# FFN weight splitting: low parts of the last two units of each block made by a negated ScalarE copy and an accumulating GpSimd DMA, with new semaphore counts

A Trainium2 kernel in raw Bass, reviewed for correctness before it was run.

## The reference

~~~python
import jax, jax.numpy as jnp
from jax import lax
import numpy as np
D_MODEL = 2048
BATCH = 1
SEQ = 256
DEPTH = 1
CHUNK = 64
EPS = 1e-6
RET_HEADS = 8
RET_QK_DIM = D_MODEL // 16
RET_V_DIM = D_MODEL // 8
RET_QK_WIDTH = RET_HEADS * RET_QK_DIM
RET_V_WIDTH = RET_HEADS * RET_V_DIM
ROPE_BASE = 10000.0
ATT_HEAD_DIM = 64
ATT_Q_HEADS = D_MODEL // ATT_HEAD_DIM
ATT_KV_HEADS = ATT_Q_HEADS // 8
ATT_Q_WIDTH = ATT_Q_HEADS * ATT_HEAD_DIM
ATT_KV_WIDTH = ATT_KV_HEADS * ATT_HEAD_DIM
ATT_WINDOW = 128
WIN_CHUNKS = ATT_WINDOW // CHUNK
SPLITS = (RET_QK_WIDTH, RET_QK_WIDTH, RET_V_WIDTH, RET_V_WIDTH, ATT_Q_WIDTH, ATT_KV_WIDTH, ATT_KV_WIDTH)
IN_WIDTH = sum(SPLITS)
N_BRANCHES = 2
D_FF = 4 * D_MODEL
kernel_name = "hybrid_retention_swa_sink_gated_block"
def rms_norm(x, g):
    xf = x.astype(jnp.float32)
    y = xf * lax.rsqrt(jnp.mean(xf * xf, axis=-1, keepdims=True) + EPS)
    return (y * g.astype(jnp.float32)).astype(x.dtype)
def rotary(t, pos):
    half = t.shape[-1] // 2
    inv = ROPE_BASE ** (-jnp.arange(half, dtype=jnp.float32) / half)
    ang = pos[:, None] * inv[None, :]
    cos = jnp.cos(ang)[None, :, None, :]
    sin = jnp.sin(ang)[None, :, None, :]
    tf = t.astype(jnp.float32)
    t1, t2 = tf[..., :half], tf[..., half:]
    return jnp.concatenate([t1 * cos - t2 * sin, t1 * sin + t2 * cos], axis=-1)
def retention_chunkwise(q, k, v):
    b, s, h, dk = q.shape
    dv = v.shape[-1]
    nc = s // CHUNK
    log_gamma = jnp.log1p(-jnp.exp2(-5.0 - jnp.arange(h, dtype=jnp.float32)))
    qc = q.astype(jnp.float32).reshape(b, nc, CHUNK, h, dk)
    kc = (k.astype(jnp.float32) * dk ** -0.5).reshape(b, nc, CHUNK, h, dk)
    vc = v.astype(jnp.float32).reshape(b, nc, CHUNK, h, dv)
    pos = jnp.arange(CHUNK, dtype=jnp.float32)
    intra_decay = jnp.exp(log_gamma[:, None, None] * jnp.abs(pos[:, None] - pos[None, :]))
    scores = jnp.einsum('bnihd,bnjhd->bnhij', qc, kc) * intra_decay
    intra = jnp.einsum('bnhij,bnjhe->bnihe', scores, vc)
    k_decay = jnp.exp(log_gamma[:, None] * (CHUNK - 1 - pos)[None, :])
    kv = jnp.einsum('bnjhd,hj,bnjhe->nbhde', kc, k_decay, vc)
    chunk_decay = jnp.exp(log_gamma * CHUNK)[:, None, None]
    def step(state, kv_n):
        return state * chunk_decay + kv_n, state
    init = jnp.zeros((b, h, dk, dv), jnp.float32)
    _, states = lax.scan(step, init, kv)
    q_decay = jnp.exp(log_gamma[:, None] * (pos + 1.0)[None, :])
    inter = jnp.einsum('bnihd,hi,nbhde->bnihe', qc, q_decay, states)
    return (intra + inter).reshape(b, s, h, dv)
def sliding_window_gqa_sinks(q, k, v, sinks):
    b, s, hq, dh = q.shape
    hkv = k.shape[2]
    g = hq // hkv
    nc = s // CHUNK
    prev = WIN_CHUNKS - 1
    qc = q.reshape(b, nc, CHUNK, hkv, g, dh)
    def windows(t):
        tp = jnp.pad(t.reshape(b, nc, CHUNK, hkv, dh), ((0, 0), (prev, 0), (0, 0), (0, 0), (0, 0)))
        return jnp.concatenate([tp[:, i:i + nc] for i in range(WIN_CHUNKS)], axis=2)
    kw, vw = windows(k), windows(v)
    logits = jnp.einsum('bnqhgd,bnkhd->bhgnqk', qc, kw).astype(jnp.float32) * (dh ** -0.5)
    key_chunk = jnp.arange(nc)[:, None] - prev + jnp.arange(WIN_CHUNKS * CHUNK)[None, :] // CHUNK
    valid = (key_chunk >= 0)[:, None, :]
    logits = jnp.where(valid, logits, -jnp.inf)
    sink = sinks.astype(jnp.float32).reshape(hkv, g)[None, :, :, None, None, None]
    m = jnp.maximum(jnp.max(logits, axis=-1, keepdims=True), sink)
    p = jnp.exp(logits - m)
    p = p / (jnp.sum(p, axis=-1, keepdims=True) + jnp.exp(sink - m))
    out = jnp.einsum('bhgnqk,bnkhd->bnqhgd', p.astype(v.dtype), vw)
    return out.reshape(b, s, hq * dh)
def setup_inputs(seed: int = 0) -> dict:
    key = jax.random.key(seed)
    ks = jax.random.split(key, 14)
    f32 = jnp.float32
    def w(k, shape, fan_in):
        return jax.random.normal(k, shape, f32) * (fan_in ** -0.5)
    def gain(k, shape):
        return 1.0 + 0.02 * jax.random.normal(k, shape, f32)
    return {
        "x": jax.random.normal(ks[0], (BATCH, SEQ, D_MODEL), f32),
        "norm_mix_g": gain(ks[1], (DEPTH, D_MODEL)),
        "w_in": w(ks[2], (DEPTH, D_MODEL, IN_WIDTH), D_MODEL),
        "ret_norm_g": gain(ks[3], (DEPTH, RET_V_WIDTH)),
        "attn_sinks": 0.5 * jax.random.normal(ks[4], (DEPTH, ATT_Q_HEADS), f32),
        "w_ret_branch": w(ks[5], (DEPTH, RET_V_WIDTH, D_MODEL), RET_V_WIDTH),
        "w_attn_branch": w(ks[6], (DEPTH, ATT_Q_WIDTH, D_MODEL), ATT_Q_WIDTH),
        "w_gate": w(ks[7], (DEPTH, D_MODEL, N_BRANCHES * D_MODEL), D_MODEL),
        "w_out": w(ks[8], (DEPTH, D_MODEL, D_MODEL), D_MODEL),
        "norm_ffn_g": gain(ks[9], (DEPTH, D_MODEL)),
        "w_up": w(ks[10], (DEPTH, D_MODEL, D_FF), D_MODEL),
        "w_down": w(ks[11], (DEPTH, D_FF, D_MODEL), D_FF),
        "norm_final_g": gain(ks[12], (D_MODEL,)),
    }
def reference(x, norm_mix_g, w_in, ret_norm_g, attn_sinks, w_ret_branch, w_attn_branch,
              w_gate, w_out, norm_ffn_g, w_up, w_down, norm_final_g):
    b, s, _ = x.shape
    pos = jnp.arange(s, dtype=jnp.float32)
    offsets = np.cumsum(SPLITS)[:-1].tolist()
    for l in range(DEPTH):
        h = rms_norm(x, norm_mix_g[l])
        proj = jnp.einsum('bsd,de->bse', h, w_in[l])
        rq, rk, rv, rg, aq, ak, av = jnp.split(proj, offsets, axis=-1)
        rq = rotary(rq.reshape(b, s, RET_HEADS, RET_QK_DIM), pos)
        rk = rotary(rk.reshape(b, s, RET_HEADS, RET_QK_DIM), pos)
        ret = retention_chunkwise(rq, rk, rv.reshape(b, s, RET_HEADS, RET_V_DIM))
        ret = ret * lax.rsqrt(jnp.mean(ret * ret, axis=-1, keepdims=True) + EPS)
        ret = ret.reshape(b, s, RET_V_WIDTH) * ret_norm_g[l].astype(jnp.float32)
        ret = (jax.nn.silu(rg.astype(jnp.float32)) * ret).astype(x.dtype)
        y_ret = jnp.einsum('bse,ed->bsd', ret, w_ret_branch[l])
        att = sliding_window_gqa_sinks(aq.reshape(b, s, ATT_Q_HEADS, ATT_HEAD_DIM),
                                       ak.reshape(b, s, ATT_KV_HEADS, ATT_HEAD_DIM),
                                       av.reshape(b, s, ATT_KV_HEADS, ATT_HEAD_DIM),
                                       attn_sinks[l])
        y_att = jnp.einsum('bse,ed->bsd', att, w_attn_branch[l])
        gates = jax.nn.sigmoid(jnp.einsum('bsd,de->bse', h, w_gate[l]).astype(jnp.float32))
        g_ret, g_att = jnp.split(gates, N_BRANCHES, axis=-1)
        merged = (g_ret * y_ret.astype(jnp.float32) + g_att * y_att.astype(jnp.float32)).astype(x.dtype)
        x = x + jnp.einsum('bsd,de->bse', merged, w_out[l])
        h2 = rms_norm(x, norm_ffn_g[l])
        u = jnp.square(jax.nn.relu(jnp.einsum('bsd,df->bsf', h2, w_up[l])))
        x = x + jnp.einsum('bsf,fd->bsd', u, w_down[l])
    return rms_norm(x, norm_final_g)
_drawn_inputs = setup_inputs
def setup_inputs(seed=0):
    import zlib
    import numpy as np
    out = dict(_drawn_inputs(seed))
    spreads = {}
    factors = {'norm_mix_g': 3.837,
     'ret_norm_g': 22.49,
     'attn_sinks': 195.07,
     'norm_ffn_g': 11.478,
     'norm_final_g': 24.535}
    for name, (base, spread) in spreads.items():
        noise = np.random.default_rng([zlib.crc32(name.encode()), seed]).standard_normal(out[name].shape)
        drawn = base * np.exp(spread * noise) if base else spread * noise
        out[name] = __import__('jax').numpy.asarray(drawn.astype(out[name].dtype))
    for name, factor in factors.items():
        out[name] = (out[name] * factor).astype(out[name].dtype)
    return out
~~~

## The kernel before

This version passed the check below.

Parts that the change does not touch are left out, as marked.

~~~python
import concourse.bass as bass
from concourse import mybir
from contextlib import ExitStack
import numpy as np
P = 128
D = 2048
S = 256
TILES = S // P
COLS = 512
KCH = D // P
UNITS = 8
UCH = KCH // UNITS
SQ = 32
LOADS = 4
GROUPS = D // COLS
GCH = COLS // P
EPS = 1e-6
CHUNK = 64
NCHUNK = S // CHUNK
RET_HEADS = 8
RET_QK = D // 16
RET_V = D // 8
ATT_D = 64
KV_HEADS = 4
RET_COLS = S + (S - P)
ATT_SCALE = ATT_D ** -0.5
OFF_RQK = 0
OFF_RV = 2 * RET_HEADS * RET_QK
OFF_RG = OFF_RV + D
OFF_AQ = OFF_RG + D
OFF_AKV = OFF_AQ + D
SMALL = P + 2 * TILES * (RET_QK // 2) + 4 * KCH
KEYS = [(0, CHUNK, 0), (0, 2 * CHUNK, 0), (CHUNK, 2 * CHUNK, 1), (2 * CHUNK, 2 * CHUNK, 2)]
class Block:
    def __init__(self, first, step=0, j=0):
        self.number = j * step + first
        self.parity = first % 2
        self.turn = j * (step // 2) + first // 2
        self.reused = first >= 2
        self.very_first = first == 0
    def unit(self, u):
        return self.number * UNITS + (u + 1)
def later(n):
    return not (type(n) is int and n == 0)
class Steps:
    def __init__(self, sem):
        self.sem, self.base, self.here, self.total = sem, 0, 0, 0
    def step(self, instruction):
        instruction.then_inc(self.sem, 1)
        self.here += 1
        self.total += 1
    def wait(self, engine):
        engine.wait_ge(self.sem, self.base + self.here)
    def enter_loop(self, j, first, per):
        self.before, self.base, self.here = self.total, j * per + (self.total - first * per), 0
    def leave_loop(self, turns, per):
        assert self.here == per, (self.here, per)
        self.total = self.before + turns * per
        self.base, self.here = self.total, 0
LAST = 68
ACT_COLS, DVE_COLS = 768, 640
WARM_UP = 16
OWN_STAGE1, OWN_STAGE2, OWN_STAGE3, OWN_STAGE4 = 18, 1, 1, 1
def build(nc, x, x_t, w_in, w_ret, w_att, w_gate, w_out, w_up, w_down, g_fin,
          small_c, decay_c, out):
    f32, f32r = mybir.dt.float32, mybir.dt.float32r
    ALU, ACT, AX = mybir.AluOpType, mybir.ActivationFunctionType, mybir.AxisListType
    ds = bass.ds
    ctx = ExitStack()
    with ctx:
        here = [(nc.sbuf_base + 63) // 64 * 64]
        def place(name, shape, dt, at=None):
            size = int(np.prod(shape[1:])) * 4
            if at is None:
                at = here[0]
                here[0] += (size + 31) // 32 * 32
            return nc.alloc_sbuf_tensor_at(name, shape, dt, offset=at)
        def sem(name):
            return ctx.enter_context(nc.semaphore(name))
        K = 1024
        at_a = here[0]
        ta_hi = place("ta_hi", [P, KCH, S], f32r)
        ta_lo = place("ta_lo", [P, KCH, S], f32r)
        at_b = here[0]
        tb_hi = place("tb_hi", [P, KCH, S], f32r)
# ... lines 86 to 121 left out
        sums = place("sums", [P, 4], f32)
        den = place("den", [P, 4], f32)
        rden = place("rden", [P, 4], f32)
        assert here[0] <= nc.sbuf_usable_end, here[0]
        xin = place("xin", [P, TILES, D], f32, at_b)
        xt = place("xt", [P, KCH, S], f32, at_b + 16 * K)
        junk = place("junk", [P, D], f32, at_c + 24 * K)
        qkT = place("qkT", [P, 2 * RET_HEADS, S], f32, at_c)
        qbd = place("qbd", [P, 4, NCHUNK, P], f32, at_c + 16 * K)
        decay = place("decay", [P, RET_HEADS, RET_COLS], f32, at_c + 16 * K)
        ptr = place("ptr", [P, 2, RET_COLS], f32, at_c + 28 * K)
        final = place("final", [P, TILES, D], f32, at_c)
        kT = place("kT", [P, KV_HEADS, S], f32, at_m)
        vwin = place("vwin", [P, 3, KV_HEADS, P], f32, at_m + 4 * K)
        prob = place("prob", [P, 4, P], f32, at_m + 10 * K)
        probT = place("probT", [P, 4, P], f32, at_m + 12 * K)
        acc = [ctx.enter_context(nc.psum_tensor(f"acc{i}", [P, TILES, COLS], f32)) for i in range(2)]
        tps = ctx.enter_context(nc.psum_tensor("tps", [P, GCH, S], f32))
        sps = ctx.enter_context(nc.psum_tensor("sps", [P, 4, P], f32))
        pps = ctx.enter_context(nc.psum_tensor("pps", [P, 4, P], f32))
        flat = "p a b -> p (a b)"
        rs_ps = [sps[:].rearrange(flat), pps[:].rearrange(flat)]
        out_ps = tps[:].rearrange("p (i t) e -> p i t e", t=TILES)
        raw_full = [sem(f"raw_full{s}") for s in range(LOADS)]
        hi_ready, lo_ready, unit_done = sem("hi_ready"), sem("lo_ready"), sem("unit_done")
        evacuated = [sem("evacuated0"), sem("evacuated1")]
        xt_full = [sem(f"xt_full{u}") for u in range(UNITS)]
        first_full, x_full = sem("first_full"), sem("x_full")
        xt_gained, xt_hi = sem("xt_gained"), sem("xt_hi")
        warm = sem("warm")
        const_full, fin_full = sem("const_full"), sem("fin_full")
        decay_full = sem("decay_full")
        xres_full = [sem(f"xres_full{j}") for j in range(GROUPS)]
        r_full, r_placed = sem("r_full"), sem("r_placed")
        turned_1 = sem("turned_1")
        t_full, t_free = sem("t_full"), sem("t_free")
        ret_full, ret_read = sem("ret_full"), sem("ret_read")
        t_hi = sem("t_hi")
# ... lines 160 to 175 left out
        T_K, T_Q = 0, 1
# ... lines 177 to 182 left out
        def last_slot(part, u):
            ring = (whi, wlo)[part]
            return ring[:, u * UCH:(u + 1) * UCH, :] if u < UNITS // 2 else spare[part][:, u * UCH - KCH // 2:(u + 1) * UCH - KCH // 2, :]
        turned = buf[1][:].rearrange("p t (m n) -> p (t m) n", n=S)
        def gained(u):
            return buf[2 + u % 2][:, 0, :].rearrange("p (k n) -> p k n", n=S)
        block = ctx.enter_context(nc.Block())
        @block.sync
        def _(sp):
            def load(B, src, s):
                src = src.rearrange("(k p) n -> p k n", p=P)
                sp.lower_ap_dma(src)
                if not B.very_first:
                    sp.wait_ge(lo_ready, B.number * UNITS + (2 * s + 2 - UNITS))
                sp.dma_start(raw[:, GCH * s:GCH * (s + 1), :],
                             src).then_inc(raw_full[s], 16)
            def load_block(B, w, col, row=0):
                for s in range(LOADS):
                    load(B, w[ds(row + s * 512, 512), ds(col, COLS)], s)
            def load_xt(u):
                ch = slice(u * UCH, (u + 1) * UCH)
                sp.dma_start(xt[:, ch, :], x_t[:, ch, :]).then_inc(xt_full[u], 16)
            load_xt(0)
            w = w_in[0:COLS, OFF_AKV:OFF_AKV + COLS].rearrange("(k p) n -> p k n", p=P)
            sp.dma_start(raw[:, 0:UCH, :], w[:, 0:UCH, :]).then_inc(first_full, 16)
            load_xt(1)
            sp.dma_start(raw[:, UCH:GCH, :], w[:, UCH:GCH, :]).then_inc(raw_full[0], 16)
            for s in range(1, LOADS):
                load_xt(2 * s)
                load(Block(0), w_in[s * 512:(s + 1) * 512, OFF_AKV:OFF_AKV + COLS], s)
                load_xt(2 * s + 1)
            for s in range(2):
                load(Block(1), w_in[s * 512:(s + 1) * 512, OFF_AQ:OFF_AQ + COLS], s)
            sp.dma_start(xin[:], x.rearrange("(t p) n -> p t n", p=P)).then_inc(x_full, 16)
            for s in range(2, LOADS):
                load(Block(1), w_in[s * 512:(s + 1) * 512, OFF_AQ:OFF_AQ + COLS], s)
            load_block(Block(2), w_in, OFF_RQK)
# ... lines 220 to 234 left out
            with sp.Fori(1, 4) as j:
                stage2(j)
            sp.wait_ge(s_full, 16)
            sp.dma_start(decay[:], decay_c).then_inc(decay_full, 16)
            stage3(0)
            with sp.Fori(1, 4) as j:
                stage3(j)
            sp.dma_start(gfin[:], g_fin.partition_broadcast(P)).then_inc(fin_full, 16)
            stage4(0)
            with sp.Fori(1, 4) as j:
                stage4(j)
            for j in range(GROUPS):
                if j == GROUPS - 1:
                    load_block(Block(B5), w_out, 0)
                sp.wait_ge(m_ready, j + 1)
                sp.dma_start(mix[:, :, j * COLS:(j + 1) * COLS],
                             x[:, j * COLS:(j + 1) * COLS].rearrange("(t p) n -> p t n", p=P)).then_inc(xres_full[j], 16)
# ... lines 252 to 258 left out
            stage6(0)
            with sp.Fori(1, 4) as q:
                stage6(q)
            for t in range(TILES):
                for h in range(2):
                    cols = slice(ACT_COLS + h * DVE_COLS, ACT_COLS + (h + 1) * DVE_COLS)
                    sp.wait_ge(final_dve, 2 * t + h + 1)
                    sp.dma_start(out[t * P:(t + 1) * P, cols], final[:, t, cols]).then_inc(stored, 16)
            sp.wait_ge(stored, 3 * TILES * 16)
        @block.tensor
        def _(pe):
            def gemm(B, hi, lo, u0, u1):
                for u in range(u0, u1):
                    if u == 0 and B.reused:
                        pe.wait_ge(evacuated[B.parity], B.turn)
                    pe.wait_ge(lo_ready, B.unit(u))
                    for kk in range(UCH):
                        k, slot = u * UCH + kk, (u * UCH + kk) % (KCH // 2)
                        for t in range(TILES):
                            tok = slice(t * P, (t + 1) * P)
                            for n, (a, b) in enumerate(((hi, whi), (hi, wlo), (lo, whi))):
                                last = nc.tensor.matmul(acc[B.parity][:, t, :], a[:, k, tok], b[:, slot, :],
                                                        start=(k == 0 and n == 0), stop=(k == KCH - 1 and n == 2))
                    last.then_inc(unit_done, 1)
            def scores(g, c):
                n = g * NCHUNK + c
                if c == 0:
                    pe.wait_ge(turned_1, g + (T_Q + 1))
                if later(n):
                    pe.wait_ge(exp_done, n)
                k0, kn, _ = KEYS[c]
                for pair in range(4):
                    last = nc.tensor.matmul(sps[:, pair, 0:kn], qbd[:, pair, c, :],
                                            kT[:, ds(g, 1), k0:k0 + kn].rearrange("p a n -> p (a n)"),
                                            start=True, stop=True)
                last.then_inc(s_full, 1)
            def prob_transposes(g, c):
# ... lines 296 to 299 left out
                for pair in range(4):
                    last = nc.tensor.transpose(pps[:, pair, :], prob[:, pair, :], ident)
                last.then_inc(pt_full, 1)
            def attend(g, c):
# ... lines 304 to 311 left out
            for u in range(UNITS):
                pe.wait_ge(hT_ready, u + 1)
                gemm(Block(0), ta_hi, ta_lo, u, u + 1)
            def tail_a(g, B, hi, lo):
                gemm(B, hi, lo, 0, 1)
                attend(g, 0)
# ... lines 318 to 332 left out
            def stage1(j, first):
                A, R = Block(B1, 2, j), Block(B1 + 1, 2, j)
# ... lines 335 to 363 left out
            def stage3(j, first):
                V, G = Block(B3, 2, j), Block(B3 + 1, 2, j)
# ... lines 366 to 410 left out
            def stage6(q, first, last=False):
                B = [Block(B6 + i, 8, q) for i in range(8)]
                if first:
# ... lines 414 to 416 left out
                    gemm(B[0], ta_hi, ta_lo, 6, 8)
                else:
                    gemm(B[0], ta_hi, ta_lo, 0, 8)
                for i in range(1, 5):
                    hi, lo = (ta_hi, ta_lo) if i < 4 else (tb_hi, tb_lo)
                    if i == 4:
                        pe.wait_ge(t_free, q * 4 + (T_STAGE6 + 3))
                    gemm(B[i], hi, lo, 0, 6)
                    if i == 4:
                        pe.wait_ge(t_free, q * 4 + (T_STAGE6 + 4))
                    gemm(B[i], hi, lo, 6, 8)
                for i in range(5, 8):
                    if i == 7 and last:
                        gemm_by_tile(Block(LAST))
                    else:
                        gemm(B[i], tb_hi, tb_lo, 0, 8)
            def gemm_by_tile(B):
                pe.wait_ge(evacuated[B.parity], B.turn)
                for t in range(TILES):
                    tok = slice(t * P, (t + 1) * P)
                    for u in range(UNITS):
                        if t == 0:
                            pe.wait_ge(lo_ready, B.unit(u))
                        for kk in range(UCH):
                            k = u * UCH + kk
                            whi_k, wlo_k = [last_slot(part, u)[:, kk, :] for part in range(2)]
                            for n, (a, b) in enumerate(((tb_hi, whi_k), (tb_hi, wlo_k), (tb_lo, whi_k))):
                                done = nc.tensor.matmul(acc[B.parity][:, t, :], a[:, k, tok], b,
                                                        start=(k == 0 and n == 0), stop=(k == KCH - 1 and n == 2))
                    done.then_inc(tile_done, 1)
            stage6(0, True)
            with pe.Fori(1, 3) as q:
                stage6(q, False)
            stage6(3, False, True)
        @block.scalar
        def _(act):
            def split(B, u0, u1):
                for u in range(u0, u1):
                    if B.very_first and u == 0:
                        act.wait_ge(first_full, 16)
                    elif u % 2 == 0 or (B.very_first and u == 1):
                        act.wait_ge(raw_full[u // 2], B.number * 16 + 16)
                    if not B.very_first or u >= 4:
                        act.wait_ge(unit_done, B.unit(u - 4))
                    s = u * UCH % (KCH // 2)
                    nc.scalar.activation(whi[:, s:s + UCH, :], raw[:, u * UCH:(u + 1) * UCH, :],
                                         ACT.Copy).then_inc(hi_ready, 1)
            def scaled(B, dst, func, scale):
                act.wait_ge(unit_done, B.unit(UNITS - 1))
                for t in range(TILES):
                    last = nc.scalar.activation(dst[:, t, :], acc[B.parity][:, t, :], func, scale=scale[:, t:t + 1])
                return last
            def hi_from_turned(turn, dst, g):
                act.wait_ge(t_full, turn + 1)
                nc.scalar.activation(dst[:, ds(g * GCH, GCH), :], turned, ACT.Copy).then_inc(t_hi, 1)
            def hi_from_gained(turn, src, dst, g):
                act.wait_ge(t_free, turn + 1)
                nc.scalar.activation(dst[:, ds(g * GCH, GCH), :], src[:].rearrange("p t (k n) -> p (t k) n", n=S),
                                     ACT.Copy).then_inc(t_hi, 1)
            def exps(g, c):
                n = g * NCHUNK + c
# ... lines 478 to 481 left out
                for pair in range(4):
                    nc.scalar.activation(prob[:, pair, 0:kn], sps[:, pair, 0:kn], ACT.Exp, scale=ATT_SCALE,
                                         bias=negm[:, pair:pair + 1], accum_out=sums[:, pair:pair + 1])
                nc.scalar.activation(es[:], esd[:], ACT.Exp).then_inc(exp_done, 1)
            def probs_out(g, c):
                n = g * NCHUNK + c
                act.wait_ge(pt_full, n + 1)
                if c:
                    act.wait_ge(av_full, n)
                nc.scalar.activation(probT[:], pps[:], ACT.Copy).then_inc(pt_ready, 1)
            def attended_hi(g, c):
                act.wait_ge(av_full, g * NCHUNK + c + 1)
# ... lines 494 to 500 left out
            B = Block(0)
            for u in range(UNITS):
                if u % 2:
                    split(B, u, u + 1)
                act.wait_ge(xt_gained, u + 1)
                nc.scalar.activation(ta_hi[:, u * UCH:(u + 1) * UCH, :], gained(u), ACT.Copy).then_inc(xt_hi, 1)
                if u % 2 == 0:
                    split(B, u, u + 1)
# ... lines 509 to 527 left out
            def stage1(j, first):
                A, R = Block(B1, 2, j), Block(B1 + 1, 2, j)
                if first:
# ... lines 531 to 537 left out
                    act.wait_ge(rstd_ready, 1)
                    act.wait_ge(unit_done, Block(0).unit(UNITS - 1))
                    kd = buf[1][:].rearrange("p t (g e d) -> p t g e d", e=2, d=ATT_D)
                    vd = vwin[:].rearrange("p w g (e d) -> p w g e d", e=2)
# ... lines 542 to 551 left out
                else:
                    tail_a(j - 1, A)
                    tail_r(j - 1, R)
                    act.wait_ge(turned_1, j + T_Q)
                scaled(A, buf[0], ACT.Copy, rstd).then_inc(evacuated[1], 1)
                split(R, 4, 7)
                if not first:
# ... lines 559 to 573 left out
            with act.Fori(1, 4) as j:
                G, A = Block(B2, 2, j), Block(B2 + 1, 2, j)
# ... lines 576 to 594 left out
            def stage3(j, first):
                V, G = Block(B3, 2, j), Block(B3 + 1, 2, j)
# ... lines 597 to 599 left out
                else:
                    tail3(j - 1, V)
                    act.wait_ge(rs_full, j * 2)
                nc.scalar.activation(kst[:], qkT[:, ds(j * 2 + RET_HEADS, 2), :], ACT.Copy).then_inc(kst_ready, 1)
                split(G, 0, 2)
                if not first:
                    hi_from_gained(j + (T_STAGE3 - 1), buf[2], tb_hi, j - 1)
                split(G, 2, 4)
                if not first:
                    act.wait_ge(ret_full, j)
                scaled(V, buf[0], ACT.Copy, rstd).then_inc(evacuated[1], 1)
                split(G, 4, 8)
            stage3(0, True)
            with act.Fori(1, 4) as j:
                stage3(j, False)
            def stage4(j, first):
                G, R = Block(B4, 2, j), Block(B4 + 1, 2, j)
# ... lines 617 to 625 left out
                if first:
                    act.wait_ge(retT_ready, 4)
                else:
                    act.wait_ge(evacuated[0], R.turn)
                scaled(G, buf[2], ACT.Tanh, rstd_half).then_inc(evacuated[1], 1)
# ... lines 631 to 634 left out
            def residual_squares(B, j, done):
                act.wait_ge(evacuated[B.parity], B.turn + 1)
                for t in range(TILES):
                    last = nc.scalar.activation(buf[3][:, t, :], mix[:, t, j * COLS:(j + 1) * COLS], ACT.Square,
                                                accum_out=ssq2[:, t, j:j + 1])
                last.then_inc(done, 1)
            for j in range(GROUPS + 1):
                B = Block(B5 + j)
                split(B, 0, 5)
                if j:
                    if j == 1:
                        act.wait_ge(t_full, T_STAGE4 + 4)
                    residual_squares(Block(B5 + j - 1), j - 1, x1_sq)
                split(B, 5, 7)
                if j == 0:
                    hi_from_turned(T_STAGE4 + 3, tc_hi, 3)
                else:
                    hi_from_gained(T_STAGE5 + j - 1, buf[2], ta_hi, j - 1)
                split(B, 7, 8)
            def stage6(q, first, last=False):
                B = [Block(B6 + i, 8, q) for i in range(8)]
                if not first:
                    split(B[0], 0, 5)
                    residual_squares(Block(B6 - 1, 8, q), 3, down_sq)
                    split(B[0], 5, 8)
                for i in range(1, 5):
                    split(B[i], 0, 4)
                    if first and i == 1:
                        act.wait_ge(rstd2_ready, 1)
                    else:
                        act.wait_ge(t_full, q * 4 + (T_STAGE6 + i - 1))
                    scaled_relu(B[i - 1])
                    split(B[i], 4, 8)
                    hi_from_turned(q * 4 + (T_STAGE6 + i - 1), tb_hi, i - 1)
                for i in range(5, 8):
                    if i == 7 and last:
                        split_last(B[i])
                    else:
                        split(B[i], 0, 5)
                    residual_squares(B[i - 1], i - 5, down_sq)
                    if i < 7 or not last:
                        split(B[i], 5, 8)
            def split_last(B):
                for u in range(UNITS):
                    if u % 2 == 0:
                        act.wait_ge(raw_full[u // 2], B.number * 16 + 16)
                    if u < UNITS // 2:
                        act.wait_ge(unit_done, B.unit(u - 4))
                    nc.scalar.activation(last_slot(0, u), raw[:, u * UCH:(u + 1) * UCH, :], ACT.Copy).then_inc(hi_ready, 1)
            def scaled_relu(B):
                scaled(B, buf[0], ACT.Relu, rstd2).then_inc(evacuated[B.parity], 1)
            stage6(0, True)
            with act.Fori(1, 3) as q:
                stage6(q, False)
            stage6(3, False, True)
            j = GROUPS - 1
            for t in range(TILES):
                act.wait_ge(added, t + 1)
                nc.scalar.activation(buf[3][:, t, :], mix[:, t, j * COLS:(j + 1) * COLS], ACT.Square,
                                     accum_out=ssq2[:, t, j:j + 1]).then_inc(last_sq, 1)
                act.wait_ge(rstd3_ready, t + 1)
                act.wait_ge(final_g, 1)
                nc.scalar.activation(final[:, t, 0:ACT_COLS], final[:, t, 0:ACT_COLS], ACT.Copy,
                                     scale=rstd3[:, t:t + 1]).then_inc(final_act, 1)
                act.wait_ge(final_act, t + 1)
                act.dma_start(out[t * P:(t + 1) * P, 0:ACT_COLS], final[:, t, 0:ACT_COLS]).then_inc(stored, 16)
        @block.vector
        def _(dve):
            V_ = nc.vector
            mine = Steps(own)
            def split(B, u0, u1):
                for u in range(u0, u1):
                    dve.wait_ge(hi_ready, B.unit(u))
                    s = u * UCH % (KCH // 2)
                    V_.tensor_tensor(wlo[:, s:s + UCH, :], raw[:, u * UCH:(u + 1) * UCH, :],
                                     whi[:, s:s + UCH, :].bitcast(f32), ALU.subtract).then_inc(lo_ready, 1)
            pieces = [(i, o) for i in range(0, P, SQ) for o in range(0, P, SQ)]
            def turn(src, dst, n0, n1, done=None):
                for i, o in pieces[n0:n1]:
                    last = V_.transpose(dst(i, o), src[i:i + SQ, :, :, o:o + SQ])
                if done:
                    last.then_inc(done, 1)
            def by_chunk(src):
                return src.rearrange("p t (m f) -> p m t f", f=P)
            def to_tokens(dst):
                dst = dst.rearrange("p m (t n) -> p m t n", n=P)
                return lambda i, o: dst[o:o + SQ, :, :, i:i + SQ]
            def to_qbd(i, o):
                at = o // CHUNK * CHUNK + i % CHUNK
                return qbd[o:o + SQ].rearrange("p m (t c) n -> p m t c n", t=TILES)[:, :, :, i // CHUNK, at:at + SQ]
            def split_and_turn(B, u0, u1, before, src, ready, n):
                dve.wait_ge(ready, n)
                dve.wait_ge(t_free, before)
                for u in range(u0, u1):
                    at = [16 * (u - u0 + i) // (u1 - u0) for i in range(2)]
                    turn(by_chunk(src), to_tokens(turned), at[0], at[1], t_full if u == u1 - 1 else None)
                    split(B, u, u + 1)
            def gain(turn, dst, gains, g):
                dve.wait_ge(t_full, turn + 1)
                gsl = gains[:, ds(g * GCH, GCH)].unsqueeze(2).to_broadcast([P, GCH, S])
                V_.tensor_tensor(dst[:].rearrange("p t (k n) -> p (t k) n", n=S), turned, gsl, ALU.mult).then_inc(t_free, 1)
            def lo_from_gained(n, src, hi, lo, g, done):
                dve.wait_ge(t_hi, n)
                V_.tensor_tensor(lo[:, ds(g * GCH, GCH), :], src[:].rearrange("p t (k n) -> p (t k) n", n=S),
                                 hi[:, ds(g * GCH, GCH), :].bitcast(f32), ALU.subtract).then_inc(done, 1)
            def lo_from_turned(n, hi, lo, g):
                dve.wait_ge(t_hi, n)
                V_.tensor_tensor(lo[:, ds(g * GCH, GCH), :], turned, hi[:, ds(g * GCH, GCH), :].bitcast(f32),
# ... lines 743 to 746 left out
            B = Block(0)
# ... lines 748 to 798 left out
            def rotate(g, B):
                dve.wait_ge(unit_done, B.unit(UNITS - 1))
                half = RET_QK // 2
                v = acc[B.parity][:].rearrange("p t (h x d) -> p t h x d", x=2, d=half)
# ... lines 803 to 809 left out
                mine.step(V_.tensor_tensor(tmp[2], v[:, :, :, 1, :], cos, ALU.mult))
                V_.tensor_tensor(tmp[3], v[:, :, :, 0, :], sin, ALU.mult).then_inc(evacuated[B.parity], 1)
                dve.wait_ge(turned_1, g + T_Q)
                dve.wait_ge(evacuated[B.parity], B.turn + 1)
                V_.tensor_tensor(o[:, :, :, 0, :], tmp[0], tmp[1], ALU.subtract)
                V_.tensor_tensor(o[:, :, :, 1, :], tmp[2], tmp[3], ALU.add).then_inc(rope_ready, 1)
            def tail_a(g, B, R):
                split(B, 0, 2)
# ... lines 818 to 837 left out
            def stage1(j, first):
                A, R = Block(B1, 2, j), Block(B1 + 1, 2, j)
                if first:
                    split(A, 0, 5)
                    dve.wait_ge(ssq_ready, 2)
                    V_.tensor_scalar(msq[:, 0:2], ssq[:], 1.0 / D, EPS, ALU.mult, ALU.add).then_inc(ms_ready, 1)
                    dve.wait_ge(pow_ready, 1)
                    V_.tensor_scalar(rstd_half[:], rstd[:], 0.5, None, ALU.mult).then_inc(rstd_ready, 1)
# ... lines 846 to 882 left out
            def gated_attention(j):
                B = Block(B2 + 1, 2, j)
                dve.wait_ge(unit_done, B.unit(UNITS - 1))
                mine.wait(dve)
                V_.tensor_tensor(mix[:, :, ds(j * COLS, COLS)], buf[2][:], acc[0][:], ALU.mult).then_inc(evacuated[0], 1)
            tail_a(3, Block(B2), Block(B2 - 1))
            tail_r(3, Block(B2 + 1))
# ... lines 890 to 902 left out
            def tail3(j, B):
                split(B, 0, 2)
                dve.wait_ge(rssq_ready, j + 1)
                V_.tensor_scalar(msq[:], ssqr[:].rearrange("p i t -> p (i t)"), 1.0 / RET_V, EPS, ALU.mult, ALU.add).then_inc(rms_ready, 1)
                split(B, 2, 3)
                dve.wait_ge(rpow_ready, j + 1)
# ... lines 909 to 914 left out
                dve.wait_ge(ret_read, j + 1)
                V_.tensor_tensor(buf[3][:], buf[1][:], acc[0][:], ALU.mult).then_inc(evacuated[0], 1)
                dve.wait_ge(evacuated[0], Block(B3 + 1, 2, j).turn + 1)
                V_.scalar_tensor_tensor(buf[3][:].rearrange(flat), buf[2][:].rearrange(flat), 1.0,
                                        buf[3][:].rearrange(flat), ALU.add, ALU.mult).then_inc(gated_ready, 1)
                split(B, 4, 5)
                dve.wait_ge(gated_ready, j + 1)
# ... lines 922 to 935 left out
            def stage3(j, first):
                V, G = Block(B3, 2, j), Block(B3 + 1, 2, j)
# ... lines 938 to 954 left out
            def merge(j):
                B = Block(B4 + 1, 2, j)
                dve.wait_ge(unit_done, B.unit(UNITS - 1))
                mine.wait(dve)
                dve.wait_ge(t_full, j + T_STAGE4)
                V_.tensor_tensor(buf[3][:], buf[2][:], acc[0][:], ALU.mult).then_inc(evacuated[0], 1)
                dve.wait_ge(evacuated[0], B.turn + 1)
                V_.tensor_tensor(buf[3][:], buf[3][:], mix[:, :, ds(j * COLS, COLS)], ALU.add).then_inc(m_ready, 1)
            def stage4(j, first):
                G, R = Block(B4, 2, j), Block(B4 + 1, 2, j)
# ... lines 965 to 981 left out
            def add_residual(B, j):
                dve.wait_ge(unit_done, B.unit(UNITS - 1))
                sl = mix[:, :, j * COLS:(j + 1) * COLS]
                V_.tensor_tensor(sl, sl, acc[B.parity][:], ALU.add).then_inc(evacuated[B.parity], 1)
            def inverse_rms(done):
                mine.step(V_.tensor_reduce(sum2[:], ssq2[:], AX.X, ALU.add))
                mine.wait(dve)
                V_.tensor_scalar(msq[:, 0:2], sum2[:], 1.0 / D, EPS, ALU.mult, ALU.add).then_inc(done, 1)
            for j in range(GROUPS + 1):
                B = Block(B5 + j)
# ... lines 992 to 1012 left out
            def square(B):
                dve.wait_ge(evacuated[B.parity], B.turn + 1)
                V_.tensor_tensor(buf[0][:], buf[0][:], buf[0][:], ALU.mult).then_inc(u_ready, 1)
            def stage6(q, first, last=False):
                B = [Block(B6 + i, 8, q) for i in range(8)]
# ... lines 1018 to 1036 left out
            def split_last(B):
                for u in range(UNITS):
                    dve.wait_ge(hi_ready, B.unit(u))
                    V_.tensor_tensor(last_slot(1, u), raw[:, u * UCH:(u + 1) * UCH, :],
                                     last_slot(0, u).bitcast(f32), ALU.subtract).then_inc(lo_ready, 1)
            stage6(0, True)
            with dve.Fori(1, 3) as q:
# ... lines 1044 to 1046 left out
            for B in (Block(LAST - 3), Block(LAST - 2), Block(LAST - 1)):
                dve.wait_ge(evacuated[B.parity], B.turn + 1)
            early = (GROUPS - 1) * COLS
            V_.tensor_tensor(final[:, :, 0:early], mix[:, :, 0:early],
                             gfin[:, 0:early].unsqueeze(1).to_broadcast([P, TILES, early]), ALU.mult).then_inc(final_g, 1)
            dve.wait_ge(down_sq, 15)
            for t in range(TILES):
                sl = mix[:, t, early:D]
                dve.wait_ge(tile_done, t + 1)
                V_.tensor_tensor(sl, sl, acc[0][:, t, :], ALU.add).then_inc(added, 1)
                dve.wait_ge(added, t + 1)
                V_.tensor_tensor(final[:, t, early:D], sl, gfin[:, early:D], ALU.mult).then_inc(final_g, 1)
                dve.wait_ge(last_sq, t + 1)
                mine.step(V_.tensor_reduce(sum2[:, t:t + 1], ssq2[:, t, :], AX.X, ALU.add))
                mine.wait(dve)
                V_.tensor_scalar(msq[:, t:t + 1], sum2[:, t:t + 1], 1.0 / D, EPS, ALU.mult, ALU.add).then_inc(ms3_ready, 1)
                dve.wait_ge(rstd3_ready, t + 1)
                dve.wait_ge(final_g, t + 2)
# ... lines 1065 to 1068 left out
        def _(pool):
            nc.gpsimd.memset(mhalf[:], -0.5).then_inc(mhalf_set, 1)
            pool.wait_ge(mhalf_set, 1)
            pool.wait_ge(ms_ready, 1)
            nc.gpsimd.tensor_tensor(rstd[:], msq[:, 0:2], mhalf[:, 0:2], ALU.pow).then_inc(pow_ready, 1)
            pool.wait_ge(vshift, 1)
            for g in range(KV_HEADS):
                if g:
                    pool.wait_ge(av_full, g * NCHUNK)
                nc.gpsimd.tensor_copy(vst[:], vwin[:, :, g, :]).then_inc(vst_ready, 1)
            for j in range(4):
                pool.wait_ge(rms_ready, j + 1)
                nc.gpsimd.tensor_tensor(powr[:].rearrange("p i t -> p (i t)"), msq[:], mhalf[:], ALU.pow).then_inc(rpow_ready, 1)
            pool.wait_ge(ms2_ready, 1)
            nc.gpsimd.tensor_tensor(rstd2[:], msq[:, 0:2], mhalf[:, 0:2], ALU.pow).then_inc(rstd2_ready, 1)
            for t in range(TILES):
                pool.wait_ge(ms3_ready, t + 1)
                nc.gpsimd.tensor_tensor(rstd3[:, t:t + 1], msq[:, t:t + 1], mhalf[:, t:t + 1], ALU.pow).then_inc(rstd3_ready, 1)
def constants():
    half = RET_QK // 2
    inv = (np.float32(10000.0) ** (-np.arange(half, dtype=np.float32) / np.float32(half))).astype(np.float32)
    ang = np.arange(S, dtype=np.float32)[:, None] * inv[None, :]
    cs = np.stack([np.cos(ang), np.sin(ang)]).astype(np.float32)
    rope = np.ascontiguousarray(cs.reshape(2, TILES, P, half).transpose(2, 0, 1, 3))
    n = np.arange(S)
    lg = np.log1p(-np.exp2(-5.0 - np.arange(RET_HEADS)))
    full = np.exp(lg[:, None, None] * np.abs(n[:, None] - n[None, :])) * RET_QK ** -0.5
    full = full * (n[:, None] // CHUNK <= n[None, :] // CHUNK)
    decay = np.concatenate([full[:, :P, :], full[:, P:, P:]], axis=2).transpose(1, 0, 2)
    return np.eye(P, dtype=np.float32), rope, np.ascontiguousarray(decay.astype(np.float32))
def kernel(x, norm_mix_g, w_in, ret_norm_g, attn_sinks, w_ret_branch, w_attn_branch, w_gate, w_out,
           norm_ffn_g, w_up, w_down, norm_final_g):
# ... lines 1101 to 1104 left out
    def columns(g):
        return np.asarray(g).reshape(KCH, P).T
    sinks = np.repeat(np.asarray(attn_sinks).reshape(16, 2).T, P // 2, axis=0)
    small = np.concatenate([ident, rope.reshape(P, -1), columns(norm_mix_g), columns(ret_norm_g),
# ... lines 1109 to 1117 left out
    for name, a in given.items():
        arrays["in_" + name] = np.ascontiguousarray(a)
        args[name] = nc.dram_tensor("in_" + name, a.shape, mybir.dt.float32, kind="ExternalInput").ap()
    out = nc.dram_tensor("out_0", (S, D), mybir.dt.float32, kind="ExternalOutput").ap()
# ... lines 1122 to 1125 left out
~~~

## The change

In the FFN blocks the change takes a quarter of the weight low-part subtractions away from VectorE. For units 6 and 7, ScalarE writes the rounded negative of the raw weights into a new buffer `low4`. A GpSimd DMA then adds the raw weights onto it, leaving raw minus high. VectorE makes only six low parts per FFN block, so `lo_ready` gets a new numbering, and `low_set` and `low_full` order the new path. The last block keeps its own split.

~~~diff
--- before.py
+++ after.py
@@ -37,9 +37,16 @@
         self.parity = first % 2
         self.turn = j * (step // 2) + first // 2
         self.reused = first >= 2
         self.very_first = first == 0
+        self.ffn = first >= FFN
+        self.follows = first > FFN
+        self.before = j * step + (first - 1 - FFN)
     def unit(self, u):
+        return self.number * UNITS + (u + 1)
+    def low(self, u):
+        if self.ffn:
+            return self.number * DVE_UNITS + (u + 1 + FFN * (UNITS - DVE_UNITS))
         return self.number * UNITS + (u + 1)
 def later(n):
     return not (type(n) is int and n == 0)
 class Steps:
@@ -57,8 +64,10 @@
         assert self.here == per, (self.here, per)
         self.total = self.before + turns * per
         self.base, self.here = self.total, 0
 LAST = 68
+FFN = 37
+DVE_UNITS = 6
 ACT_COLS, DVE_COLS = 768, 640
 WARM_UP = 16
 OWN_STAGE1, OWN_STAGE2, OWN_STAGE3, OWN_STAGE4 = 18, 1, 1, 1
 def build(nc, x, x_t, w_in, w_ret, w_att, w_gate, w_out, w_up, w_down, g_fin,
@@ -130,8 +139,9 @@
         qbd = place("qbd", [P, 4, NCHUNK, P], f32, at_c + 16 * K)
         decay = place("decay", [P, RET_HEADS, RET_COLS], f32, at_c + 16 * K)
         ptr = place("ptr", [P, 2, RET_COLS], f32, at_c + 28 * K)
         final = place("final", [P, TILES, D], f32, at_c)
+        low4 = place("low4", [P, (UNITS - DVE_UNITS) * UCH, COLS], f32r, at_c + 16 * K)
         kT = place("kT", [P, KV_HEADS, S], f32, at_m)
         vwin = place("vwin", [P, 3, KV_HEADS, P], f32, at_m + 4 * K)
         prob = place("prob", [P, 4, P], f32, at_m + 10 * K)
         probT = place("probT", [P, 4, P], f32, at_m + 12 * K)
@@ -143,8 +153,9 @@
         rs_ps = [sps[:].rearrange(flat), pps[:].rearrange(flat)]
         out_ps = tps[:].rearrange("p (i t) e -> p i t e", t=TILES)
         raw_full = [sem(f"raw_full{s}") for s in range(LOADS)]
         hi_ready, lo_ready, unit_done = sem("hi_ready"), sem("lo_ready"), sem("unit_done")
+        low_set, low_full = sem("low_set"), sem("low_full")
         evacuated = [sem("evacuated0"), sem("evacuated1")]
         xt_full = [sem(f"xt_full{u}") for u in range(UNITS)]
         first_full, x_full = sem("first_full"), sem("x_full")
         xt_gained, xt_hi = sem("xt_gained"), sem("xt_hi")
@@ -192,9 +203,15 @@
             def load(B, src, s):
                 src = src.rearrange("(k p) n -> p k n", p=P)
                 sp.lower_ap_dma(src)
                 if not B.very_first:
-                    sp.wait_ge(lo_ready, B.number * UNITS + (2 * s + 2 - UNITS))
+                    if not B.ffn or not B.follows:
+                        sp.wait_ge(lo_ready, B.number * UNITS + (2 * s + 2 - UNITS))
+                    elif s < DVE_UNITS // 2:
+                        sp.wait_ge(lo_ready, (B.before + FFN) * DVE_UNITS + (2 * s + 2 + FFN * (UNITS - DVE_UNITS)))
+                    else:
+                        sp.wait_ge(low_full, B.before * 16 + 16)
+                        sp.wait_ge(hi_ready, B.number * UNITS)
                 sp.dma_start(raw[:, GCH * s:GCH * (s + 1), :],
                              src).then_inc(raw_full[s], 16)
             def load_block(B, w, col, row=0):
                 for s in range(LOADS):
@@ -270,15 +287,21 @@
             def gemm(B, hi, lo, u0, u1):
                 for u in range(u0, u1):
                     if u == 0 and B.reused:
                         pe.wait_ge(evacuated[B.parity], B.turn)
-                    pe.wait_ge(lo_ready, B.unit(u))
+                    by_dma = B.ffn and u >= DVE_UNITS
+                    if by_dma:
+                        pe.wait_ge(low_full, B.before * 16 + 32)
+                        pe.wait_ge(hi_ready, B.unit(u))
+                    else:
+                        pe.wait_ge(lo_ready, B.low(u))
                     for kk in range(UCH):
                         k, slot = u * UCH + kk, (u * UCH + kk) % (KCH // 2)
+                        low = low4[:, k - DVE_UNITS * UCH, :] if by_dma else wlo[:, slot, :]
                         for t in range(TILES):
                             tok = slice(t * P, (t + 1) * P)
-                            for n, (a, b) in enumerate(((hi, whi), (hi, wlo), (lo, whi))):
-                                last = nc.tensor.matmul(acc[B.parity][:, t, :], a[:, k, tok], b[:, slot, :],
+                            for n, (a, b) in enumerate(((hi, whi[:, slot, :]), (hi, low), (lo, whi[:, slot, :]))):
+                                last = nc.tensor.matmul(acc[B.parity][:, t, :], a[:, k, tok], b,
                                                         start=(k == 0 and n == 0), stop=(k == KCH - 1 and n == 2))
                     last.then_inc(unit_done, 1)
             def scores(g, c):
                 n = g * NCHUNK + c
@@ -435,9 +458,9 @@
                 for t in range(TILES):
                     tok = slice(t * P, (t + 1) * P)
                     for u in range(UNITS):
                         if t == 0:
-                            pe.wait_ge(lo_ready, B.unit(u))
+                            pe.wait_ge(lo_ready, B.low(u))
                         for kk in range(UCH):
                             k = u * UCH + kk
                             whi_k, wlo_k = [last_slot(part, u)[:, kk, :] for part in range(2)]
                             for n, (a, b) in enumerate(((tb_hi, whi_k), (tb_hi, wlo_k), (tb_lo, whi_k))):
@@ -460,8 +483,13 @@
                         act.wait_ge(unit_done, B.unit(u - 4))
                     s = u * UCH % (KCH // 2)
                     nc.scalar.activation(whi[:, s:s + UCH, :], raw[:, u * UCH:(u + 1) * UCH, :],
                                          ACT.Copy).then_inc(hi_ready, 1)
+            def negated(B):
+                if B.ffn:
+                    act.wait_ge(raw_full[LOADS - 1], B.number * 16 + 16)
+                    act.wait_ge(unit_done, B.number * UNITS)
+                    nc.scalar.activation(low4[:], raw[:, DVE_UNITS * UCH:KCH, :], ACT.Copy, scale=-1.0).then_inc(low_set, 1)
             def scaled(B, dst, func, scale):
                 act.wait_ge(unit_done, B.unit(UNITS - 1))
                 for t in range(TILES):
                     last = nc.scalar.activation(dst[:, t, :], acc[B.parity][:, t, :], func, scale=scale[:, t:t + 1])
@@ -644,8 +672,9 @@
                 if j:
                     if j == 1:
                         act.wait_ge(t_full, T_STAGE4 + 4)
                     residual_squares(Block(B5 + j - 1), j - 1, x1_sq)
+                negated(B)
                 split(B, 5, 7)
                 if j == 0:
                     hi_from_turned(T_STAGE4 + 3, tc_hi, 3)
                 else:
@@ -655,16 +684,18 @@
                 B = [Block(B6 + i, 8, q) for i in range(8)]
                 if not first:
                     split(B[0], 0, 5)
                     residual_squares(Block(B6 - 1, 8, q), 3, down_sq)
+                    negated(B[0])
                     split(B[0], 5, 8)
                 for i in range(1, 5):
                     split(B[i], 0, 4)
                     if first and i == 1:
                         act.wait_ge(rstd2_ready, 1)
                     else:
                         act.wait_ge(t_full, q * 4 + (T_STAGE6 + i - 1))
                     scaled_relu(B[i - 1])
+                    negated(B[i])
                     split(B[i], 4, 8)
                     hi_from_turned(q * 4 + (T_STAGE6 + i - 1), tb_hi, i - 1)
                 for i in range(5, 8):
                     if i == 7 and last:
@@ -672,8 +703,9 @@
                     else:
                         split(B[i], 0, 5)
                     residual_squares(B[i - 1], i - 5, down_sq)
                     if i < 7 or not last:
+                        negated(B[i])
                         split(B[i], 5, 8)
             def split_last(B):
                 for u in range(UNITS):
                     if u % 2 == 0:
@@ -702,9 +734,9 @@
         def _(dve):
             V_ = nc.vector
             mine = Steps(own)
             def split(B, u0, u1):
-                for u in range(u0, u1):
+                for u in range(u0, min(u1, DVE_UNITS) if B.ffn else u1):
                     dve.wait_ge(hi_ready, B.unit(u))
                     s = u * UCH % (KCH // 2)
                     V_.tensor_tensor(wlo[:, s:s + UCH, :], raw[:, u * UCH:(u + 1) * UCH, :],
                                      whi[:, s:s + UCH, :].bitcast(f32), ALU.subtract).then_inc(lo_ready, 1)
@@ -1080,8 +1112,13 @@
                 pool.wait_ge(rms_ready, j + 1)
                 nc.gpsimd.tensor_tensor(powr[:].rearrange("p i t -> p (i t)"), msq[:], mhalf[:], ALU.pow).then_inc(rpow_ready, 1)
             pool.wait_ge(ms2_ready, 1)
             nc.gpsimd.tensor_tensor(rstd2[:], msq[:, 0:2], mhalf[:, 0:2], ALU.pow).then_inc(rstd2_ready, 1)
+            def lows(n):
+                pool.wait_ge(low_set, n + 1)
+                pool.dma_start(low4[:].bitcast(f32), raw[:, DVE_UNITS * UCH:KCH, :], accum_op=ALU.add).then_inc(low_full, 16)
+            for n in range(LAST - FFN):
+                lows(n)
             for t in range(TILES):
                 pool.wait_ge(ms3_ready, t + 1)
                 nc.gpsimd.tensor_tensor(rstd3[:, t:t + 1], msq[:, t:t + 1], mhalf[:, t:t + 1], ALU.pow).then_inc(rstd3_ready, 1)
 def constants():
~~~

## The check

The check is the build for the chip, then a run in the instruction-level simulator with its race detector on. The run must end, and the outputs must be finite and agree with the reference within bounds. The ways it can end:

A. it passes
B. a data race: two accesses to the same memory (SBUF, PSUM or DRAM) that nothing orders, a PSUM bank conflict among them
C. a semaphore race: a wait that different increments can meet, or an increment or clear that is not ordered with a wait and can change what the wait sees
D. deadlock or hang: instructions wait on each other for ever, whether the build finds the cycle, the simulator stops, or the run times out
E. NaN or inf turns up in an output or on the way
F. wrong values: finite, but they differ from the reference by more than the check allows
G. a read of memory that was never written or still holds another tile's data, or an access out of bounds
H. the build refuses the kernel: no space, an operand or instruction that the hardware rules do not allow, or a check of the builder such as low-precision accumulation
I. the chip stops the program with an error

## The review, before the run

**Numbering.** `LAST = 68` is block 7 of turn 3, so B6 = 68 - 31 = 37 = `FFN`. Blocks 0 to 36 raise `lo_ready` 8 times each, giving 296. Blocks 37 to 67 raise it 6 times each.
- `low(u)` = 6n + 74 + u + 1 equals 296 + 6(n - 37) + u + 1, which is right, also for block 68 with its eight units.
- `before` = n - 38. PE waits `low_full` for 16(n - 36), and the load waits for 16(n - 37). Both are right.
- Pool issues `LAST - FFN` = 31 DMAs. ACT calls `negated` once for each of blocks 37 to 67.

**`low4`.**
- ACT writes it after `act.wait_ge(unit_done, B.number * UNITS)`, so PE has finished reading the previous contents.
- The DMA waits `low_set` and PE waits `low_full`. No two DMAs are in flight together.
- It takes 8 KiB at `at_c + 16 * K`, clear of `final` (16 KiB at `at_c`) and of `junk`. Any earlier GEMM operand there has been read once `unit_done` reaches 296.

**`raw` units 6 and 7.** In the branch for following blocks the reload waits `low_full` and `hi_ready`, which covers the negated copy, the high copy and the DMA read. Safe.

**`wlo` and `whi` reuse.** ACT still waits `unit_done` four units back, and VectorE follows `hi_ready`. Safe.

**Pool order.** `rstd2` comes before the first DMA. It needs the squares of block 36, which ACT makes before `negated` of block 37. No cycle shows.

**Numerics.** `low4` is the rounded -raw plus raw, the same residue as before provided rounding is symmetric in sign. PE reads as f32r bytes that a DMA last wrote as f32. The residue should have few enough bits, but a builder check on f32r producers is possible. An accumulating DMA must be issued from GpSimd (the Trainium skill, "DMA: Bandwidth & Descriptors"), and it is.

**The doubtful place: `self.follows = first > FFN`.** This tests `first` alone and ignores `j`. The load chooses its wait by it:

`if not B.ffn or not B.follows: sp.wait_ge(lo_ready, B.number * UNITS + (2 * s + 2 - UNITS))`

That count assumes every earlier block gave 8 increments. It holds for block 37, where s = 0 waits for 290 and the predecessor, block 36, is an old-style block.

The FFN runs four turns of eight blocks. PE and ACT name them `Block(B6 + i, 8, q)`. The body of the sync engine's `stage6` is left out. However, it is called for q = 0 and then under `sp.Fori(1, 4)`, and there are exactly 32 blocks. It must therefore load eight per turn, and almost surely names them the same way.

The first block of turn q ≥ 1 then has `first` = 37, so `follows` is False although FFN blocks precede it. For q = 1:
- The number is 45, and s = 0 waits for `lo_ready` ≥ 360 + 2 - 8 = 354.
- After block 44 VectorE has raised 296 + 8·6 = 344.
- The right threshold is 44·6 + 74 + 2 = 340.
- The missing ten increments would have to come from blocks 45 and 46.
- VectorE needs `hi_ready` of block 45, ACT needs `raw_full[0]` at 45·16 + 16, and that comes from the load that is waiting.

Nothing else raises `lo_ready`, so SP, ACT, VectorE, PE and then Pool all stop at the start of the second turn. Turn 0 runs through, because block 37 is served by the old formula and blocks 38 to 44 by the new one. A test that also looked at `j`, such as `first > FFN or later(j)`, would close this.

No access in turn 0 looks unordered, so a race report before the stall is unlikely. The remaining doubt is the left-out naming in the sync `stage6` and a build refusal over f32r.

Chances: A 6%, B 3%, C 1%, D 80%, E 1%, F 2%, G 1%, H 5%, I 1%.

Forecast: D

## The result

The version deadlocked.

~~~text
DeadlockException: Deadlock detected!
simulate(): machine quiescent with 30 timeline(s) still parked — deadlock:
  core 0 I-10353: parked on SemWait { wait: SyncWait { sync_type: semaphore, id: 107, ant_name: Some("low_set"), wait_mode: sem_ge_imm, wait_value: Some(9), wait_reg: None }, receive_overhead_ns: 8 }
  core 0 I-10565: parked on SemWait { wait: SyncWait { sync_type: semaphore, id: 100, ant_name: Some("raw_full0"), wait_mode: sem_ge_reg, wait_value: None, wait_reg: Some("Activation_tmp_7616") }, receive_overhead_ns: 4 }
  core 0 I-4493: parked on DeviceAcquire { device: Engine { engine: PE, component: WAIT_STAGE }, role: OTHER, parts: DeviceParts { mask: 65535, mode: 0 } }
  core 0 I-4493: parked on SemWait { wait: SyncWait { sync_type: semaphore, id: 105, ant_name: Some("lo_ready"), wait_mode: sem_ge_reg, wait_value: None, wait_reg: Some("PE_tmp_4490") }, receive_overhead_ns: 29 }
  core 0 I-4494: parked on DeviceAcquire { device: Engine { engine: PE, component: WAIT_STAGE }, role: OTHER, parts: DeviceParts { mask: 65535, mode: 0 } }
  core 0 I-4495: parked on DeviceAcquire { device: Engine { engine: PE, component: WAIT_STAGE }, role: OTHER, parts: DeviceParts { mask: 65535, mode: 0 } }
  core 0 I-4496: parked on DeviceAcquire { device: Engine { engine: PE, component: WAIT_STAGE }, role: OTHER, parts: DeviceParts { mask: 65535, mode: 0 } }
  core 0 I-4497: parked on DeviceAcquire { device: Engine { engine: PE, component: WAIT_STAGE }, role: OTHER, parts: DeviceParts { mask: 65535, mode: 0 } }
  core 0 I-4498: parked on DeviceAcquire { device: Engine { engine: PE, component: WAIT_STAGE }, role: OTHER, parts: DeviceParts { mask: 65535, mode: 0 } }
  core 0 I-4499: parked on DeviceAcquire { device: Engine { engine: PE, component: WAIT_STAGE }, role: OTHER, parts: DeviceParts { mask: 65535, mode: 0 } }
  core 0 I-4500: parked on DeviceAcquire { device: Engine { engine: PE, component: WAIT_STAGE }, role: OTHER, parts: DeviceParts { mask: 65535, mode: 0 } }
  core 0 I-616: parked on SemWait { wait: SyncWait { sync_type: semaphore, id: 105, ant_name: Some("lo_ready"), wait_mode: sem_ge_reg, wait_value: None, wait_reg: Some("SP_tmp_613") }, receive_overhead_ns: 0 }
  core 0 I-972
~~~

## The repair

A later version passed the same check. Against the failing version:

~~~diff
--- before.py
+++ after.py
@@ -33,19 +33,19 @@
 KEYS = [(0, CHUNK, 0), (0, 2 * CHUNK, 0), (CHUNK, 2 * CHUNK, 1), (2 * CHUNK, 2 * CHUNK, 2)]
 class Block:
     def __init__(self, first, step=0, j=0):
         self.number = j * step + first
         self.parity = first % 2
         self.turn = j * (step // 2) + first // 2
         self.reused = first >= 2
         self.very_first = first == 0
         self.ffn = first >= FFN
-        self.follows = first > FFN
+        self.follows = first > FFN or (first == FFN and later(j))
         self.before = j * step + (first - 1 - FFN)
     def unit(self, u):
         return self.number * UNITS + (u + 1)
     def low(self, u):
         if self.ffn:
             return self.number * DVE_UNITS + (u + 1 + FFN * (UNITS - DVE_UNITS))
         return self.number * UNITS + (u + 1)
 def later(n):
     return not (type(n) is int and n == 0)
~~~

## Why

**The fault.** `self.follows = first > FFN` looks only at `first`. The FFN runs four turns of eight blocks. PE and ACT name them `Block(B6 + i, 8, q)`, with B6 = 37 = `FFN`. Block 0 of each turn therefore has `first` equal to 37 in every turn, and `follows` is False for it. That is right in turn 0, where block 36 comes before and has eight low parts. It is wrong for blocks 45, 53 and 61.

The sync engine's `load` then takes its first branch: `sp.wait_ge(lo_ready, B.number * UNITS + (2 * s + 2 - UNITS))`. That formula credits every earlier block with eight increments. After the change, VectorE gives six per FFN block before the last, because `split` stops at `min(u1, DVE_UNITS) if B.ffn else u1`.

For block 45 and s = 0 the wait asks for 360 + 2 - 8 = 354. After block 44 `lo_ready` stands at 37·8 + 8·6 = 344. At s = 0 the same formula would be short by 10, 26 and 42 in the three later turns.

**The cycle, in code order.**
- SP has the wait for 354 directly before the `dma_start` that raises `raw_full[0]` for block 45.
- ACT's `split` waits for that `raw_full[0]` at 45·16 + 16 = 736, ahead of the high copy that raises `hi_ready`.
- VectorE's `split` waits for `hi_ready` at 361, ahead of the subtraction that raises `lo_ready`.

So SP waits for increments that can only follow its own load.

**The message fits.** Pool is parked on `low_set` with `wait_value: Some(9)`. Its loop is unrolled, so this is n = 8, block 45, and the eight blocks 37 to 44 have been negated. ACT is parked on `raw_full0`. Between `negated` of block 44 and `negated` of block 45, only unit 0 of block 45 waits on that semaphore. A wait on `lo_ready` is held in `SP_tmp_613`, and another in `PE_tmp_4490`; PE's would be `low(0)` = 345.

**The repair.** Its only changed line is `self.follows = first > FFN or (first == FFN and later(j))`. `later(j)` is False for the plain integer 0 and True for a loop variable or a larger integer. Block 37 keeps the old formula, while blocks 45, 53 and 61 take the new branches.

For block 45, `before` is 7. Loads s = 0 to 2 now wait for 44·6 + 74 + 2s + 2, which is 340 at s = 0. Load s = 3 waits `low_full` ≥ 128, the eighth DMA, and `hi_ready` ≥ 360. Those are exactly the last uses of the `raw` quarters being overwritten. This cures the fault: the wait still protects `raw`, now with a count that can be reached.

**Not settled.** The register values are not printed and the parked list is cut off, so 354, 344 and 345 come from the code. The body of SP's `stage6` is left out, so its block names are inferred. A repair that changes only the case `first == FFN` and passes supports that inference.

## On a chip

It would hang on a chip too, because the awaited `lo_ready` count can only be raised by work that needs the load held behind the wait; this rests on the counts in the code and was not run on a chip. The Trainium skill, "Debugging Trainium Hangs", names an unsatisfiable set of semaphore waits among the usual causes of a kernel hang, and says that an execute that outlives its limit is reported as a timeout or as status 1204.

## The review in hindsight

The review was right in letter and in cause. The deciding step was to test `follows` on the first block of a later turn instead of the first turn: number 45, needed 354, raised 344. It then followed the missing increments through VectorE and ACT back to the waiting load.

The place it foresaw matches the report: `low_set` stuck short of 9 and ACT on `raw_full0`. It marked the naming in the left-out sync `stage6` as an inference, which was fair.

Its suggested test, `first > FFN or later(j)`, differs in form from the repair. It has the same effect in `load`, where blocks below `FFN` are already caught by `not B.ffn`; that form was not run.

Its leftover doubt about a build refusal over f32r is answered by the repaired version. That version keeps the accumulating DMA into `low4[:].bitcast(f32)` and passed the same check.

## What to carry to other kernels

When a change alters how many increments a block gives, recompute every wait on that semaphore and compare it with the running total, including the first block of the second loop turn. A flag for "the block before is of the new kind" must depend on the turn as well as the position in the loop body where, as here, position 0 has a predecessor of a different kind in turn 0 than in later turns. An unrolled first turn can run cleanly and still hide the error.
